# A change to a kernel

A Trainium2 kernel in Tile. Each change is traced through the code before it is run; then its result is given, and at the end why.

## The inputs

From the reference program:

~~~python
D_MODEL = 2048
BATCH = 1
SEQ = 256
DEPTH = 2
CHUNK = 64
Q_BLOCK = 128
N_MIXERS = 2
CONV_WIDTH = 31
N_HEADS = 16
QK_NOPE_DIM = 128
QK_ROPE_DIM = 64
V_HEAD_DIM = 128
Q_LORA_RANK = 512
KV_LORA_RANK = 512
D_FF = 4 * D_MODEL
ROPE_THETA = 10000.0
NORM_EPS = 1e-6
LN_EPS = 1e-5
N_CONV_LAYERS = (DEPTH + 1) // 2
N_MLA_LAYERS = DEPTH // 2
kernel_name = "hybrid_conformer_conv_mla_sqrelu_trunk"
_drawn_inputs = setup_inputs
def setup_inputs(seed: int = 0) -> dict:
    key = jax.random.key(seed)
    ks = iter(jax.random.split(key, 32))
    f32 = jnp.float32
    def dense(shape, fan_in):
        return jax.random.normal(next(ks), shape, f32) * (fan_in ** -0.5)
    def gain(shape):
        return 1.0 + 0.02 * jax.random.normal(next(ks), shape, f32)
    def bias(shape):
        return 0.02 * jax.random.normal(next(ks), shape, f32)
    Nc, Nm, D = N_CONV_LAYERS, N_MLA_LAYERS, D_MODEL
    x = jax.random.normal(next(ks), (BATCH, SEQ, D), f32)
    positions = jnp.broadcast_to(jnp.arange(SEQ, dtype=jnp.int32)[None, :], (BATCH, SEQ))
    return {
        "x": x,
        "positions": positions,
        "norm_mixer_g": gain((DEPTH, D)),
        "norm_mlp_g": gain((DEPTH, D)),
        "conv_w_pw1": dense((Nc, D, 2 * D), D),
        "conv_b_pw1": bias((Nc, 2 * D)),
        "conv_w_dw": dense((Nc, CONV_WIDTH, D), CONV_WIDTH),
        "conv_b_dw": bias((Nc, D)),
        "conv_ln_g": gain((Nc, D)),
        "conv_ln_b": bias((Nc, D)),
        "conv_w_pw2": dense((Nc, D, D), D),
        "conv_b_pw2": bias((Nc, D)),
        "mla_w_in": dense((Nm, D, Q_LORA_RANK + KV_LORA_RANK + QK_ROPE_DIM), D),
        "mla_q_norm_g": gain((Nm, Q_LORA_RANK)),
        "mla_kv_norm_g": gain((Nm, KV_LORA_RANK)),
        "mla_w_q_up": dense((Nm, Q_LORA_RANK, N_HEADS * (QK_NOPE_DIM + QK_ROPE_DIM)), Q_LORA_RANK),
        "mla_w_kv_up": dense((Nm, KV_LORA_RANK, N_HEADS * (QK_NOPE_DIM + V_HEAD_DIM)), KV_LORA_RANK),
        "mla_w_o": dense((Nm, N_HEADS * V_HEAD_DIM, D), N_HEADS * V_HEAD_DIM),
        "mlp_w1": dense((DEPTH, D, D_FF), D),
        "mlp_w2": dense((DEPTH, D_FF, D), D_FF),
        "final_norm_g": gain((D,)),
    }
def setup_inputs(seed=0):
    import zlib
    import numpy as np
    out = dict(_drawn_inputs(seed))
    spreads = {}
    factors = {'norm_mixer_g': 4.019,
     'conv_b_pw1': 4.105,
     'conv_ln_g': 3.94,
     'conv_ln_b': 4.626,
     'conv_b_pw2': 2.671,
     'mla_q_norm_g': 8.0,
     'mla_kv_norm_g': 8.0,
     'final_norm_g': 2.905}
    for name, (base, spread) in spreads.items():
        noise = np.random.default_rng([zlib.crc32(name.encode()), seed]).standard_normal(out[name].shape)
        drawn = base * np.exp(spread * noise) if base else spread * noise
        out[name] = __import__('jax').numpy.asarray(drawn.astype(out[name].dtype))
    for name, factor in factors.items():
        out[name] = (out[name] * factor).astype(out[name].dtype)
    return out
~~~

## The kernel

This version passes the check below. Parts that the changes do not touch are left out, as marked.

~~~python
import math
from contextlib import ExitStack
from fractions import Fraction
import concourse.bass as bass
import concourse.tile as tile
from concourse import mybir
from concourse._compat import with_exitstack
from concourse.masks import make_identity
F32 = mybir.dt.float32
F32R = mybir.dt.float32r
BF16 = mybir.dt.bfloat16
I32 = mybir.dt.int32
AF = mybir.ActivationFunctionType
ALU = mybir.AluOpType
AX = mybir.AxisListType
P = 128
D = 2048
KC = D // P
T = 2
S = T * P
FF = 4 * D
NB = 512
NNB = D // NB
W = 31
PAD = W - 1
H = 16
DN = 128
DR = 64
DV = 128
QR = 512
KR = 512
CHUNK = 64
HALVES = 2
PAD_CONST = 24
PAD_SMALL = 32
PAD_RIGHT = 48
PAD_KV = 8
PAD_O = 56
WB = 6
LOOK = WB // 2 - 1
LAST_PE = 22
SIDE = 2
LAST_SIDE = (3, 6, 4)
JOIN = 14
LEAD = 7
# ... lines 46 to 52 stand in the diff
LN_EPS = 1e-5
SCALE = (DN + DR) ** -0.5
NEG = -1.0e30
TWO_PI = 2.0 * math.pi
def two_pi_parts(n, bits=6):
    rest = Fraction("6.283185307179586476925286766559005768394338798750")
    parts, lsb = [], Fraction(1, 8)
    for _ in range(n):
        q = (rest // lsb) * lsb
        parts.append(float(q))
        rest -= q
        lsb /= 1 << bits
    return parts
PI_PARTS = two_pi_parts(9)
@with_exitstack
def trunk_kernel(
    ctx: ExitStack,
    tc: tile.TileContext,
    x: bass.AP,
    positions: bass.AP,
    norm_mixer_g: bass.AP,
    norm_mlp_g: bass.AP,
    conv_w_pw1: bass.AP,
    conv_b_pw1: bass.AP,
    conv_w_dw: bass.AP,
    conv_b_dw: bass.AP,
    conv_ln_g: bass.AP,
    conv_ln_b: bass.AP,
    conv_w_pw2: bass.AP,
    conv_b_pw2: bass.AP,
    mla_w_in: bass.AP,
    mla_q_norm_g: bass.AP,
    mla_kv_norm_g: bass.AP,
    mla_w_q_up: bass.AP,
    mla_w_kv_up: bass.AP,
    mla_w_o: bass.AP,
    mlp_w1: bass.AP,
    mlp_w2: bass.AP,
    final_norm_g: bass.AP,
    inv_freq: bass.AP,
    out: bass.AP,
):
    nc = tc.nc
    PSUM = bass.MemoryType.PSUM
    const = ctx.enter_context(tc.tile_pool(name="const", bufs=1))
    main = ctx.enter_context(tc.tile_pool(name="main", bufs=1))
    wpool = ctx.enter_context(tc.tile_pool(name="wpool", bufs=2))
    small = ctx.enter_context(tc.tile_pool(name="small", bufs=2))
    psum, psum_cx = {}, [ExitStack()]
    def repool(name, **banks):
        psum_cx[0].close()
        psum_cx[0] = ExitStack()
        psum.clear()
        for kind, n in banks.items():
            psum[kind] = psum_cx[0].enter_context(tc.tile_pool(name=kind + name, bufs=n, space=PSUM, reuse_waits="tile"))
    ctx.callback(lambda: psum_cx[0].close())
    const.tile([P, PAD_CONST], F32, name="pad_const")
    small.tile([P, PAD_SMALL], F32, tag="pad_small", name="pad_small", bufs=1)
    edge = ctx.enter_context(tc.tile_pool(name="edge", bufs=1, side="right"))
# ... lines 112 to 114 left out
    def nm(s):
        uid[0] += 1
        return f"{s}_{uid[0]}"
    def acc_tile():
        return psum["acc"].tile([P, NB], F32, tag="acc", name=nm("acc"))
    def tr_tile():
        return psum["tr"].tile([P, NB], F32, tag="tr", name=nm("tr")) if "tr" in psum else acc_tile()
    def load(srcs, nj):
        raw = wpool.tile([P, nj, sum(src.shape[-1] for src in srcs)], F32, tag="raw", name=nm("raw"), bufs=3)
        at = 0
        for src in srcs:
            nc.sync.dma_start(raw[:, :, at : at + src.shape[-1]], src)
            at += src.shape[-1]
        return raw
    def split_half(raw, h, eng):
        _, nj, cols = raw.shape
        js = slice(h * nj // 2, (h + 1) * nj // 2)
        hi = wpool.tile([P, nj // 2, cols], F32R, tag="hi", name=nm("hi"), bufs=WB)
        lo = wpool.tile([P, nj // 2, cols], F32R, tag="lo", name=nm("lo"), bufs=WB)
        nc.scalar.activation(hi, raw[:, js, :], AF.Copy)
        eng.tensor_tensor(lo, raw[:, js, :], hi.bitcast(F32), op=ALU.subtract)
        return hi, lo
    def split(raw, eng):
        half = raw.shape[1] // 2
        parts = [split_half(raw, h, eng) for h in range(2)]
        def at_j(j):
            hi, lo = parts[j // half]
            return hi[:, j % half, :], lo[:, j % half, :]
        return at_j
    def load_split(srcs, nj):
        return split(load(srcs, nj), nc.vector)
    def rows(w, k0, nk, c0, n):
        return w[k0 * P : (k0 + nk) * P, c0 : c0 + n].rearrange(
            "(j p) n -> p j n", p=P
        )
    def mm3(ps, sh, sl, mh, ml, start, stop):
        nc.tensor.matmul(ps, sh, mh, start=start, stop=False)
        nc.tensor.matmul(ps, sl, mh, start=False, stop=False)
        nc.tensor.matmul(ps, sh, ml, start=False, stop=stop)
    def hi_part(ps, hi, scale=1.0):
        nc.scalar.activation(hi, ps, AF.Copy, scale=scale)
    def lo_part(ps, hi, lo, scale=None):
        if scale is None:
            nc.vector.tensor_tensor(lo, ps, hi.bitcast(F32), op=ALU.subtract)
        else:
            nc.vector.scalar_tensor_tensor(
                out=lo, in0=ps, scalar=scale, in1=hi.bitcast(F32), op0=ALU.mult, op1=ALU.subtract
            )
    def rsqrt(ms, n, eps, name):
        v = small.tile([P, n], F32, tag=f"v{name}", name=nm("v"))
        y = small.tile([P, n], F32, tag=f"y{name}", name=nm("y"))
        t = small.tile([P, n], F32, tag=f"t{name}", name=nm("t"))
        nc.vector.tensor_scalar(v, ms, scalar1=eps, scalar2=None, op0=ALU.add)
        nc.scalar.activation(t, v, AF.Sqrt)
        nc.vector.reciprocal(y, t)
        nc.vector.scalar_tensor_tensor(out=t, in0=y, scalar=-0.5, in1=y, op0=ALU.mult, op1=ALU.mult)
        nc.vector.tensor_tensor(t, t, v, op=ALU.mult)
        nc.vector.scalar_tensor_tensor(out=y, in0=t, scalar=1.5, in1=y, op0=ALU.add, op1=ALU.mult)
        return y
    def warm(fn):
        w = small.tile([P, 1], F32, tag="warm", name=nm("warm"))
        nc.scalar.activation(w, ident[:, 0:1], fn)
    def keep_warm(src, n):
        pt = acc_tile()
        for i in range(n):
            nc.tensor.transpose(pt[:, i % 4 * P : (i % 4 + 1) * P], src, ident)
    def rms_rstd(ssq, n_parts, dim, name):
        ms = small.tile([P, T], F32, tag=f"ms{name}", name=nm("ms"))
        if n_parts > 1:
            nc.vector.tensor_reduce(ms, ssq, axis=AX.X, op=ALU.add)
            nc.vector.tensor_scalar(ms, ms, scalar1=1.0 / dim, scalar2=None, op0=ALU.mult)
        else:
            nc.vector.tensor_scalar(ms, ssq[:, :, 0], scalar1=1.0 / dim, scalar2=None, op0=ALU.mult)
        return rsqrt(ms, T, EPS, name)
    def to_T(src, k0, hi, lo, gain, pt=None):
        pt = pt if pt is not None else tr_tile()
        for j in range(2):
            for t in range(T):
                nc.tensor.transpose(
                    pt[:, j * S + t * P : j * S + (t + 1) * P],
                    src[:, t, (k0 + j) * P : (k0 + j + 1) * P],
                    ident,
                )
        ps = [pt[:, j * S : (j + 1) * S] for j in range(2)]
        for j in range(2):
            hi_part(ps[j], hi(k0 + j), gain[:, k0 + j : k0 + j + 1])
        for j in range(2):
            lo_part(ps[j], hi(k0 + j), lo(k0 + j), gain[:, k0 + j : k0 + j + 1])
    repool("c", acc=4, tr=1, sum=3)
    xs = main.tile([P, T, D], F32, name="xs")
    for h in range(2):
        for t in range(T):
            (nc.sync, nc.scalar)[t].dma_start(
                xs[:, t, h * (D // 2) : (h + 1) * (D // 2)],
                x[0, t * P : (t + 1) * P, h * (D // 2) : (h + 1) * (D // 2)],
# ... lines 210 to 214 left out
    def stage_rows(pool, srcs, queue):
        stage = pool.tile([P, P], F32, tag="stage", name=nm("stage"), bufs=6)
# ... lines 217 to 221 left out
    def turn(dst, stage):
        n = dst.shape[-1]
# ... lines 224 to 226 left out
    n_vecs, n_vecs2 = (sum(r for _, r in v) for v in (vec_rows, vec_rows2))
# ... lines 228 to 234 left out
    def right_pool(name, bufs):
        xt_cx[0].close()
        xt_cx[0] = ExitStack()
        return xt_cx[0].enter_context(tc.tile_pool(name=name, bufs=bufs, side="right", reuse_waits="tile"))
    ctx.callback(lambda: xt_cx[0].close())
    def open_xt(name):
        pool = right_pool(name, 1)
        xt[:] = [
            pool.tile([P, KC // NNB, 2 * S], F32R, name=nm("xt")) for _ in range(NNB)
        ]
    xhl = lambda k: xt[k // 4][:, k % 4, :]
    xh = lambda k: xhl(k)[:, :S]
    xl = lambda k: xhl(k)[:, S:]
    open_xt("xt0")
    scratch = main.tile([P, NB], F32, name="scratch")
    xh_kt = lambda k, t: xh(k)[:, t * P : (t + 1) * P]
    xl_kt = lambda k, t: xl(k)[:, t * P : (t + 1) * P]
    def residual_stage(last, gain, r_scale=None):
        ssq = small.tile([P, T, NNB], F32, tag="ssq", name=nm("ssq")) if last else None
        def add(n, ps, t):
            sl = slice(n * NB, (n + 1) * NB)
            if r_scale is None:
                nc.vector.tensor_tensor(xs[:, t, sl], ps[t], xs[:, t, sl], op=ALU.add)
            else:
                nc.vector.scalar_tensor_tensor(
                    out=xs[:, t, sl], in0=ps[t], scalar=r_scale[:, t : t + 1], in1=xs[:, t, sl],
                    op0=ALU.mult, op1=ALU.add,
                )
        def prepare(n, only=None):
            sl = slice(n * NB, (n + 1) * NB)
            if last:
                if gain is not None:
                    for j in range(2):
                        to_T(xs, 4 * n + 2 * j, xh, xl, gain)
                for t in range(T) if only is None else [only]:
                    nc.scalar.activation(scratch, xs[:, t, sl], AF.Square, accum_out=ssq[:, t, n : n + 1])
        return ssq, add, prepare
    def product_A(w, k_lo, nk, hi, lo, add, prepare, blocks=range(NNB), due=(), finish=None, before=None):
        due = list(due)
        for n in blocks:
            ps = [acc_tile() for _ in range(T)]
            n_end = 3 if finish is not None and n == blocks[-1] else 0
            wjs = []
            def products(u, t):
                for j in range(4):
                    k = 4 * u + j
                    mm3(ps[t], hi(k, t), lo(k, t), *wjs[u](j), k == 0, k == nk - 1)
            for u in range(nk // 4):
                wjs.append(load_split([rows(w, k_lo + 4 * u, 4, n * NB, NB)], 4))
                if u < nk // 4 - n_end:
                    for j in range(4):
                        k = 4 * u + j
                        for t in range(T):
                            mm3(ps[t], hi(k, t), lo(k, t), *wjs[u](j), k == 0, k == nk - 1)
                while due:
                    prepare(due.pop(0))
                if u == 0 and n_end:
                    before()
            if n_end:
                for t in range(T):
                    for u in range(nk // 4 - n_end, nk // 4):
                        products(u, t)
                    add(n, ps, t)
                    prepare(n, t)
                    finish(t)
            else:
                for t in range(T):
                    add(n, ps, t)
# ... lines 303 to 465 stand in the diff
        ln_g = vecs2[:, 0:KC]
        ln_b = vecs2[:, KC : 2 * KC]
        g_q = vecs2[:, 2 * KC : 2 * KC + QR // P]
        g_kv = vecs2[:, 2 * KC + QR // P :]
        NW = W * KC // 4
        w_dw = cv.tile([P, W * KC], F32, name="w_dw")
        vecs_rows = stage_rows(cv, vec_rows, nc.scalar)
        xn = cv.tile([P, T, D], F32, tag="tok", name="xn")
        b2 = cv.tile([P, D], F32, name="b2")
        cn = cv.tile([P, T, D], F32, tag="tok", name="cn")
        sh = cv.tile([P, KC, S], F32R, name="sh")
        sl_ = cv.tile([P, KC, S], F32R, name="sl_")
        stats = cv.tile([P, T, KC // 2, 6], F32, name="stats")
        UC = 2
        NU = UC * KC
        raws, wjs = {}, {}
        def conv_load(n):
            if n < NU:
                c, k = n // UC, n % UC * 8
                raws[n] = load(
                    [rows(conv_w_pw1[0], k, 8, c * P, P), rows(conv_w_pw1[0], k, 8, D + c * P, P)], 8
                )
            elif n < NU + KC // 2:
                raws[n] = load([rows(conv_w_pw2[0], 2 * (n - NU), 2, 0, 2 * NB)], 2)
        def conv_half(n, h):
            if n < NU + KC // 2:
                wjs[n, h] = split_half(raws[n], h, nc.gpsimd if 0 < n + h and (n, h) < (NU + 1, 1) else nc.vector)
        def conv_split(n):
            conv_half(n, 0)
            conv_half(n, 1)
        def conv_w(n, j):
            half = raws[n].shape[1] // 2
            hi, lo = wjs[n, j // half]
            return hi[:, j % half, :], lo[:, j % half, :]
        def conv_mm(c, k0, nk=4):
            for k in range(k0, k0 + nk):
                wh, wl = conv_w(UC * c + k // 8, k % 8)
                for b in range(2):
                    bs = slice(b * P, (b + 1) * P)
                    o = pss[c][b][:, :S]
                    nc.tensor.matmul(o, wh[:, bs], xh(k), start=k == 0, stop=False)
                    nc.tensor.matmul(o, wh[:, bs], xl(k), start=False, stop=False)
                    nc.tensor.matmul(o, wl[:, bs], xh(k), start=False, stop=k == KC - 1)
# ... lines 509 to 512 left out
        def sum_tile():
            return psum["sum"].tile([P, NB], F32, tag="sum", name=nm("sum"))
# ... lines 515 to 518 left out
        def glu(c):
            ub = ubs[c] = cv2.tile([P, PAD + S], F32, tag="ub", name=nm("ub"), bufs=3)
            (nc.vector if c == KC - 1 else nc.gpsimd).memset(ub[:, 0:PAD], 0.0)
            sg = cv2.tile([P, S], F32, tag="sg", name=nm("sg"), bufs=1)
            va, ga = pss.pop(c)
            nc.scalar.activation(sg, ga[:, :S], AF.Sigmoid, bias=b_pw1[:, KC + c : KC + c + 1])
            if c == KC - 1:
                nc.vector.scalar_tensor_tensor(
                    out=ub[:, PAD:], in0=va[:, :S], scalar=b_pw1[:, c : c + 1], in1=sg, op0=ALU.add, op1=ALU.mult
                )
            else:
                vb = cv2.tile([P, S], F32, tag="vb", name=nm("vb"), bufs=1)
                nc.scalar.activation(vb, va[:, :S], AF.Identity, bias=b_pw1[:, c : c + 1])
                nc.gpsimd.tensor_tensor(ub[:, PAD:], vb, sg, op=ALU.mult)
        def product(c, w):
            pr = cv2.tile([P, S], F32, tag="tp", name=nm("tp"), bufs=sum(LAST_SIDE))
            nc.scalar.activation(pr, ubs[c][:, w : w + S], AF.Copy, scale=tap(c, w))
            return pr
        def diag(c, w):
            dg = cv2.tile([P, P], F32, tag="dg", name=nm("dg"), bufs=LAST_PE)
            nc.scalar.activation(dg, ident, AF.Copy, scale=tap(c, w))
            return dg
        dgs, last_sum, turns = [], [], {}
        def last_products(w0, w1):
            for w in range(w0, w1):
# ... lines 544 to 546 left out
        def start_sum(c):
# ... lines 548 to 554 left out
            else:
                pcs[c] = acc_tile()[:, :S]
                o = sum_tile()[:, :S]
                last_sum.append(o)
# ... lines 559 to 562 left out
            left[c] = list(range(w + n, W))
            left[c].insert(min(JOIN, len(left[c]) - 1), None)
        def side_sum(c):
            ps = sides[c]
            step = 1
            while step < len(ps):
                for i in range(0, len(ps) - step, 2 * step):
                    nc.gpsimd.tensor_tensor(ps[i], ps[i], ps[i + step], op=ALU.add)
                step *= 2
        def dve_tap(c):
            w = left[c].pop(0)
            out = pcs[c]
            if w is None:
                nc.vector.tensor_tensor(out, out, sides[c][0], op=ALU.add)
                return
            if c == KC - 1 and w == LAST_PE + n_side(c):
                nc.vector.tensor_scalar(
                    out, ubs[c][:, w : w + S], scalar1=tap(c, w), scalar2=b_dw[:, c : c + 1],
                    op0=ALU.mult, op1=ALU.add,
                )
                return
            if not left[c]:
                if c == KC - 1:
                    half = cv2.tile([P, S], F32, tag="half", name=nm("half"), bufs=1)
                    nc.vector.scalar_tensor_tensor(
                        out=half, in0=ubs[c][:, w : w + S], scalar=tap(c, w), in1=out, op0=ALU.mult, op1=ALU.add
                    )
                    nc.vector.tensor_tensor(ca_part(c), last_sum[0], half, op=ALU.add)
                    return
                out = ca_part(c)
            nc.vector.scalar_tensor_tensor(
                out=out, in0=ubs[c][:, w : w + S], scalar=tap(c, w), in1=pcs[c], op0=ALU.mult, op1=ALU.add
            )
        def dve_taps(c, fill):
            n, last = 0, turns.get("last")
            lead = 0 if c in (0, KC - 1) else LEAD
            while sum(len(v) for v in left.values()) > rest(c):
# ... lines 600 to 613 left out
                last = turns["last"] = k
# ... lines 615 to 641 left out
        for i in range(4):
            w_rows.append(cv.tile([P, P], F32, tag="stage", name=nm("stage"), bufs=6))
# ... lines 644 to 648 left out
        with tc.manual_schedule():
# ... lines 650 to 654 left out
            for h in range(2):
                hs = slice(h * D // 2, (h + 1) * D // 2)
# ... lines 657 to 782 left out
            for m in range(NP):
# ... lines 784 to 787 left out
                for j in range(2):
                    k = 2 * m + j
                    wh, wl = conv_w(NU + m, j)
                    for b in range(2):
                        bs = slice(b * NB, (b + 1) * NB)
# ... lines 793 to 799 left out
                sl = slice(i * NB, (i + 1) * NB)
                nc.vector.tensor_tensor(xs[:, t, sl], xs[:, t, sl], b2[:, sl], op=ALU.add)
        ssq, add, prepare = residual_stage(True, g_mlp[0])
# ... lines 803 to 806 left out
    HR = DR // 2
    with tc.tile_pool(name="rt", bufs=1, reuse_waits="tile") as rt:
# ... lines 809 to 817 left out
        MAGIC = 1.5 * 2.0**23
# ... lines 819 to 822 left out
        def turns(dst, src, unit):
            nc.vector.tensor_scalar(
                dst, src, scalar1=1.0 / (TWO_PI * unit), scalar2=MAGIC, op0=ALU.mult, op1=ALU.add
# ... lines 826 to 857 left out
    ssq = mlp(0, ssq, g_mix[1])
    with ExitStack() as cx:
        at = cx.enter_context(tc.tile_pool(name="at", bufs=1, reuse_waits="tile"))
        at2 = cx.enter_context(tc.tile_pool(name="at2", bufs=2, reuse_waits="tile"))
        def rope(dst, src, t, nh, eng):
            a, b = src[:, :, 0:HR], src[:, :, HR:DR]
            cb = cos[:, t : t + 1, :].broadcast_to([P, nh, HR])
            sb = sin[:, t : t + 1, :].broadcast_to([P, nh, HR])
# ... lines 866 to 872 left out
        HG = 4
# ... lines 874 to 878 left out
        units, pieces = [], {}
        def unit(key, srcs, shape):
# ... lines 881 to 889 left out
        def q_units(g):
            hs = slice(g * HG, (g + 1) * HG)
# ... lines 892 to 906 left out
        raws, parts = {}, {}
        def u_load(n):
            if n < len(units):
                srcs, shape = units[n]
                raw = raws[n] = wpool.tile(shape, F32, tag="raw", name=nm("raw"), bufs=3)
# ... lines 912 to 919 left out
        def w_at(key, j):
            n = pieces[key]
            half = units[n][1][1] // 2
            hi, lo = parts[n, j // half]
# ... lines 924 to 974 left out
            return [gp[0].tile([P, HG, S], F32R, tag=tag + c, name=nm(tag + c)) for c in "hl"]
# ... lines 976 to 978 left out
        def kv_piece(g, i, c):
            key = ("kvu", g, i)
# ... lines 981 to 986 left out
            if c < 2:
                o = po[:, :S]
                ns = slice(c * (DN + DV), c * (DN + DV) + DN)
                for j in range(NJ):
                    wh, wl = w_at(key, j)
# ... lines 992 to 995 left out
            else:
# ... lines 997 to 999 left out
                for j in range(NJ):
                    wh, wl = (a.rearrange("p (h n) -> p h n", h=2)[:, :, DN:] for a in w_at(key, j))
                    mm3(o, kvh[:, j, ts], kvl[:, j, ts], wh, wl, j == 0, j == NJ - 1)
                nc.vector.tensor_copy(vvs[g][:, t, 2 * i * DV : 2 * (i + 1) * DV], po[:, : 2 * DV])
        def qn_piece(g, i):
            key = ("qn", g)
# ... lines 1006 to 1011 left out
            for j in range(NJ):
                wh, wl = w_at(key, j)
# ... lines 1014 to 1017 left out
        def qp_piece(g, t):
            key = ("qp", g)
# ... lines 1020 to 1022 left out
            for j in range(NJ):
                wh, wl = w_at(key, j)
# ... lines 1025 to 1029 left out
            hl = qps[g, t] = at2.tile([P, HG, 2, DR], F32R, tag="qhl", name=nm("qhl"))
# ... lines 1031 to 1043 left out
        def qp_turn(g, m):
# ... lines 1045 to 1054 left out
            hs = slice(2 * m, 2 * m + 2)
# ... lines 1056 to 1115 left out
        def o_piece(k):
# ... lines 1117 to 1120 left out
            wh, wl = w_at(("o", m), j)
            for b in range(2):
                bs = slice(b * NB, (b + 1) * NB)
                for t in range(T):
                    mm3(ps_o[b][t], oh_kt(k, t), ol_kt(k, t), wh[:, bs], wl[:, bs], k == 0, k == H - 1)
        with tc.manual_schedule():
# ... lines 1127 to 1133 left out
            ps = [[acc_tile() for _ in range(2)] for _ in range(T)]
            for k in range(KC):
# ... lines 1136 to 1140 left out
                wh, wl = w_at(("kv", u), j)
# ... lines 1142 to 1150 left out
            ps = [acc_tile() for _ in range(T)]
            for k in range(KC):
# ... lines 1153 to 1156 left out
                wh, wl = w_at(("q", u), j)
# ... lines 1158 to 1212 left out
            for g in range(NG):
                for i in range(HG):
                    h = g * HG + i
                    n = -(-len(work) // (HG - i))
                    todo, work = work[:n], work[n:]
# ... lines 1218 to 1245 left out
        ssq, add, prepare = residual_stage(True, g_mlp[1])
# ... lines 1247 to 1255 left out
    def gained(t, n):
        sl = slice(n * NB, (n + 1) * NB)
        nc.vector.tensor_tensor(xs[:, t, sl], xs[:, t, sl], fin["g"][:, sl], op=ALU.mult)
    def finish(ssq, t):
        v = small.tile([P, 1], F32, tag="msf", name=nm("ms"))
        w = small.tile([P, 1], F32, tag="wsf", name=nm("ws"))
        y = small.tile([P, 1], F32, tag="ysf", name=nm("ys"))
        q = small.tile([P, 1], F32, tag="qsf", name=nm("qs"))
        n = NNB - 1
        nc.vector.scalar_tensor_tensor(
            out=part[t], in0=ssq[:, t, n : n + 1], scalar=1.0 / D, in1=part[t], op0=ALU.mult, op1=ALU.add
        )
        n = NNB - 2
        nc.vector.tensor_scalar(v, ssq[:, t, n : n + 1], scalar1=1.0 / D, scalar2=part[t], op0=ALU.mult, op1=ALU.add)
        nc.scalar.activation(w, v, AF.Sqrt)
        nc.vector.reciprocal(y, w)
        nc.vector.scalar_tensor_tensor(out=q, in0=y, scalar=v, in1=y, op0=ALU.mult, op1=ALU.mult)
        nc.vector.tensor_scalar(q, q, scalar1=-0.5, scalar2=1.5, op0=ALU.mult, op1=ALU.add)
        nc.vector.tensor_tensor(y, y, q, op=ALU.mult)
        for n in range(NNB):
            ob = xs[:, t, n * NB : (n + 1) * NB]
            if n >= NNB // 2:
                nc.vector.scalar_tensor_tensor(
                    out=ob, in0=ob, scalar=y, in1=fin["g"][:, n * NB : (n + 1) * NB], op0=ALU.mult, op1=ALU.mult
                )
            else:
                nc.scalar.activation(ob, ob, AF.Copy, scale=y)
            nc.sync.dma_start(out[0, t * P : (t + 1) * P, n * NB : (n + 1) * NB], ob)
    part = []
    def before(ssq):
        for t in range(T):
            m = small.tile([P, 1], F32, tag="msp", name=nm("msp"))
            nc.vector.tensor_reduce(m, ssq[:, t, : NNB // 2], axis=AX.X, op=ALU.add)
            nc.vector.tensor_scalar(m, m, scalar1=1.0 / D, scalar2=EPS, op0=ALU.mult, op1=ALU.add)
            part.append(m)
            for n in range(NNB // 2):
                gained(t, n)
# ... lines 1293 to 1298 left out
def kernel(**inputs):
# ... lines 1300 to 1306 left out
    for name, a in given.items():
        arrays[f"in_{name}"] = a
        args.append(nc.dram_tensor(f"in_{name}", a.shape, mybir.dt.from_np(a.dtype), kind="ExternalInput").ap())
    args.append(nc.dram_tensor("out_0", (1, S, D), F32, kind="ExternalOutput").ap())
# ... lines 1311 to 1314 left out
~~~

## The check

Each version is built for the chip and then run in the instruction-level simulator with its race detector on. The run must end, and the outputs must be finite and agree with the reference within bounds. A version can fail by a data race, a semaphore race, a deadlock, NaN or inf, wrong values, a read of memory that it has not written, or a refusal by the build. The simulator fills memory that was never written with NaN and refuses most reads of bytes that still belong to an earlier tile. Tile gives a tile its slot at its first write; tiles of one tag take their slots in the order in which the code first writes them, while other ready work may be reordered; a deadlock over slots is found when the kernel is built.

## Change 1, to the kernel above

~~~diff
--- before.py
+++ after.py
@@ -46,7 +46,7 @@
 REST = (16, 18, 22)
 LAST_REST = (20, 17, 0)
 FILL_AT = (5, 15)
-SEVENS = (0, 2, 4, 6, 8, 10, 12)
+SEVENS = (1, 3, 5, 7, 9, 11, 12)
 N_WARM = 14
 N_WARM_LN = (8, 26, 14)
 EPS = 1e-6
@@ -303,163 +303,272 @@
                 due.append(n)
         while due:
             prepare(due.pop(0))
-    def split_part(src, eng):
-        _, nj, cols = src.shape
-        hi = wpool.tile([P, nj, cols], F32R, tag="hi", name=nm("hi"), bufs=WB)
-        lo = wpool.tile([P, nj, cols], F32R, tag="lo", name=nm("lo"), bufs=WB)
-        nc.scalar.activation(hi, src, AF.Copy)
-        eng.tensor_tensor(lo, src, hi.bitcast(F32), op=ALU.subtract)
-        return hi, lo
     NPAIR = FF // P // HALVES // 2
-    seven = lambda p: p in SEVENS
-    LAST_SEVEN = max(p for p in range(NPAIR) if seven(p))
+    LAST_SEVEN = max(SEVENS)
+    N_SEVEN = len(SEVENS)
     A11, A22, A12, S3, S1, S2, S4 = range(7)
-    def down(w, k_lo, hs, xs_add, prepare, pre, mp, finish=None, before=None):
-        for n2 in range(NNB // 2):
+    class Unit:
+        def __init__(self, src, nj, chunks):
+            self.src, self.nj, self.chunks = src, nj, chunks
+    class Chunk:
+        def __init__(self, prep, run, after=(), flush=False):
+            self.prep, self.run, self.after, self.flush = prep, run, after, flush
+    def hi_lo(n):
+        return [wpool.tile([P, n, NB], F32R, tag=c, name=nm(c), bufs=WB) for c in ("hi", "lo")]
+    def split_into(parts, src):
+        nc.scalar.activation(parts[0], src, AF.Copy)
+        nc.vector.tensor_tensor(parts[1], src, parts[0].bitcast(F32), op=ALU.subtract)
+    def stream(units, todo):
+        raws, parts, late = {}, {}, []
+        def start(u):
+            if u < len(units):
+                raws[u] = load([units[u].src], units[u].nj)
+        chunks = [(u, c) for u, unit in enumerate(units) for c in range(len(unit.chunks))]
+        done = [0]
+        def prep():
+            n = done[0]
+            if n == len(chunks):
+                return
+            done[0] += 1
+            u, c = chunks[n]
+            held = late[:]
+            late.clear()
+            if units[u].chunks[c].flush:
+                while held:
+                    held.pop(0)()
+            more = units[u].chunks[c].prep(raws[u], parts.setdefault(u, {}))
+            if more is not None:
+                late.append(more)
+            for fn in held:
+                fn()
+            if c == units[u].last_read:
+                start(u + 3)
+        for u in range(3):
+            start(u)
+        for n, (u, c) in enumerate(chunks):
+            while done[0] < min(n + WB, len(chunks)):
+                prep()
+                if todo:
+                    todo.pop(0)()
+            if done[0] == len(chunks):
+                while late:
+                    late.pop(0)()
+            chunk = units[u].chunks[c]
+            chunk.run(parts[u])
+            todo += chunk.after
+        while todo:
+            todo.pop(0)()
+    def mlp(layer, ssq, next_gain, finish=None, before=None, last_w1=None):
+        w1, w2 = mlp_w1[layer], mlp_w2[layer]
+        units, nkh = [], FF // P // HALVES
+        r2 = small.tile([P, T], F32, tag="r2", name=nm("r2"))
+        out_ssq, pre = [], []
+        def up_unit(hs, c0, u, ps, after):
+            def chunk(h):
+                def prep(raw, parts):
+                    parts[h] = hi_lo(2)
+                    split_into(parts[h], raw[:, 2 * h : 2 * h + 2, :])
+                def run(parts):
+                    if not ps:
+                        ps.extend(acc_tile() for _ in range(4))
+                    wh, wl = parts.pop(h)
+                    for j in range(2):
+                        k = 4 * u + 2 * h + j
+                        for b in range(4):
+                            bs = slice(b * P, (b + 1) * P)
+                            nc.tensor.matmul(ps[b], wh[:, j, bs], xhl(k), start=k == 0, stop=False)
+                            nc.tensor.matmul(ps[b][:, :S], wl[:, j, bs], xh(k), start=False, stop=k == KC - 1)
+                return Chunk(prep, run, after if h == 1 else [])
+            unit = Unit(rows(w1, 4 * u, 4, c0, NB), 4, [chunk(h) for h in range(2)])
+            unit.last_read = 1
+            return unit
+        def up_steps(mp, hs, p, ps, b2):
+            held = {}
+            def square():
+                v = mp.tile([P, 2, S], F32, tag="v", name=nm("v"), bufs=2)
+                for b in range(2):
+                    nc.scalar.activation(v[:, b, :], ps[2 * b2 + b][:, S:], AF.Copy)
+                for b in range(2):
+                    nc.vector.tensor_tensor(v[:, b, :], ps[2 * b2 + b][:, :S], v[:, b, :], op=ALU.add)
+                if p in SEVENS:
+                    f = mp.tile([P, 8, P], F32, tag="W", name=nm("W"), bufs=1)
+                    nc.vector.scalar_tensor_tensor(
+                        out=f[:, 0:4, :].rearrange("p (b t) n -> p b (t n)", b=2), in0=v, scalar=0.0, in1=v,
+                        op0=ALU.max, op1=ALU.mult,
+                    )
+                    nc.gpsimd.tensor_tensor(
+                        f[:, 4:6, :], f[:, 0:1, :].broadcast_to([P, 2, P]), f[:, 1:3, :], op=ALU.subtract
+                    )
+                    nc.gpsimd.tensor_tensor(f[:, 6, :], f[:, 1, :], f[:, 5, :], op=ALU.subtract)
+                    nc.gpsimd.tensor_tensor(f[:, 7, :], f[:, 3, :], f[:, 6, :], op=ALU.subtract)
+                    held["src"], shape, tag, n = f[:, 1:8, :], [P, 7, P], "s", N_SEVEN
+                else:
+                    nc.vector.scalar_tensor_tensor(out=v, in0=v, scalar=0.0, in1=v, op0=ALU.max, op1=ALU.mult)
+                    held["src"], shape, tag, n = v, [P, 2, S], "g", NPAIR - N_SEVEN
+                held["hl"] = [mp.tile(shape, F32R, tag=tag + c, name=nm(tag + c), bufs=n) for c in "hl"]
+            def part():
+                hs[p] = held["hl"]
+                split_into(hs[p], held["src"])
+            return square, part
+        def down_units(mp, hs, hf, n2):
+            last = hf == HALVES - 1
+            nssq, _, prepare = residual_stage(last, next_gain, r2)
+            if last:
+                if not out_ssq:
+                    out_ssq.append(nssq)
+                nssq = out_ssq[0]
             na, nb = 2 * n2, 2 * n2 + 1
             banks, seen = {}, set()
             outs = {(1, nb): "P2", (1, na): "Q3", (0, nb): "P4", (0, na): "Q0"}
+            tail = last and n2 == NNB // 2 - 1 and finish is not None
+            kept = []
+            def xs_add(n, src, t):
+                sl = slice(n * NB, (n + 1) * NB)
+                nc.vector.scalar_tensor_tensor(
+                    out=xs[:, t, sl], in0=src, scalar=r2[:, t : t + 1], in1=xs[:, t, sl], op0=ALU.mult, op1=ALU.add
+                )
             def mm(name, sh, sl, mh, ml, stop):
                 if name not in banks:
                     banks[name] = acc_tile()
                 mm3(banks[name], sh, sl, mh, ml, name not in seen, stop)
                 seen.add(name)
-            def plain(p, parts, n, t):
-                for k in range(2):
-                    wh, wl = parts[k]
-                    gh, gl = (a[:, k, t * P : (t + 1) * P] for a in hs[p])
-                    bs = slice((n - na) * NB, (n - na + 1) * NB)
-                    mm(outs[t, n], gh, gl, wh[:, 0, bs], wl[:, 0, bs], p == NPAIR - 1 and k == 1)
+            def plain(p, k, part, n, t):
+                gh, gl = (a[:, k, t * P : (t + 1) * P] for a in hs[p])
+                bs = n - na
+                mm(outs[t, n], gh, gl, part[0][:, bs, :], part[1][:, bs, :], p == NPAIR - 1 and k == 1)
             def early():
                 s1, s5 = (mp.tile([P, NB], F32, tag="v", name=nm("v"), bufs=2) for _ in range(2))
                 uv = mp.tile([P, 2, NB], F32, tag="W", name=nm("W"), bufs=1)
                 u, v = uv[:, 0, :], uv[:, 1, :]
-                nc.scalar.activation(s1, banks["P1"], AF.Copy)
-                nc.scalar.activation(s5, banks["Q5"], AF.Copy)
-                nc.vector.tensor_tensor(u, s1, banks["Q6"], op=ALU.subtract)
-                nc.vector.tensor_tensor(v, u, banks["Q7"], op=ALU.subtract)
-                xs_add(nb, s1, 1)
-                xs_add(nb, v, 0)
-                nc.gpsimd.tensor_tensor(u, s5, u, op=ALU.subtract)
-                nc.gpsimd.tensor_tensor(v, s5, v, op=ALU.subtract)
-                xs_add(na, u, 1)
-                xs_add(na, v, 0)
-            last = finish is not None and n2 == NNB // 2 - 1
-            kept = []
-            for p in range(NPAIR):
-                raw = load([rows(w, k_lo + 2 * p, 2, na * NB, 2 * NB)], 2)
-                if seven(p):
-                    x = raw.rearrange("p j (b n) -> p (j b) n", b=2)
-                    tt = mp.tile([P, 2, NB], F32, tag="T", name=nm("T"), bufs=1)
-                    nc.vector.tensor_tensor(tt, x[:, 0:1, :].broadcast_to([P, 2, NB]), x[:, 1:3, :], op=ALU.add)
-                    one = split_part(x[:, 1:2, :], nc.vector)
-                    t13 = split_part(tt, nc.vector)
-                    for i in range(2):
-                        nc.vector.tensor_tensor(tt[:, i, :], tt[:, 0, :], x[:, 2 + i, :], op=ALU.add)
-                    two = split_part(x[:, 2:4, :], nc.vector)
-                    t24 = split_part(tt, nc.vector)
-                    gh, gl = hs[p]
-                    for name, f, part, i in (
-                        ("P1", A11, one, 0), ("Q5", S1, t13, 0), ("Q7", S3, t13, 1), ("Q6", S2, t24, 0),
-                        ("P4", A22, t24, 1), ("P2", A12, two, 1), ("Q3", S4, two, 0),
-                    ):
-                        mm(name, gh[:, f, :], gl[:, f, :], part[0][:, i, :], part[1][:, i, :],
-                           p == LAST_SEVEN and name in ("P1", "Q5", "Q6", "Q7"))
-                    if p == LAST_SEVEN:
-                        early()
-                else:
-                    parts = [split_half(raw, h, nc.vector) for h in range(2)]
-                    if last and p > LAST_SEVEN:
-                        kept.append((p, parts))
-                    else:
-                        for t in range(T):
-                            for n in (na, nb):
-                                plain(p, parts, n, t)
-                    if p > LAST_SEVEN and pre:
-                        prepare(pre.pop(0))
-            if last:
-                before()
+                def first():
+                    nc.scalar.activation(s1, banks["P1"], AF.Copy)
+                    nc.scalar.activation(s5, banks["Q5"], AF.Copy)
+                    nc.vector.tensor_tensor(u, s1, banks["Q6"], op=ALU.subtract)
+                    nc.vector.tensor_tensor(v, u, banks["Q7"], op=ALU.subtract)
+                def second():
+                    xs_add(nb, s1, 1)
+                    xs_add(nb, v, 0)
+                    nc.gpsimd.tensor_tensor(u, s5, u, op=ALU.subtract)
+                    nc.gpsimd.tensor_tensor(v, s5, v, op=ALU.subtract)
+                def third():
+                    xs_add(na, u, 1)
+                    xs_add(na, v, 0)
+                return [first, second, third]
+            def end():
+                for t, n in ((0, nb), (1, nb), (1, na), (0, na)):
+                    xs_add(n, banks[outs[t, n]], t)
+                if last:
+                    pre.extend((prepare, n) for n in (na, nb))
+            def finale():
+                before(nssq)
                 for t in range(T):
                     for n in (nb, na):
                         for p, parts in kept:
-                            plain(p, parts, n, t)
+                            for k in range(2):
+                                plain(p, k, parts[k], n, t)
                         xs_add(n, banks[outs[t, n]], t)
                         prepare(n, t)
-                    finish(t)
-            else:
-                for t, n in ((0, nb), (1, nb), (1, na), (0, na)):
-                    xs_add(n, banks[outs[t, n]], t)
-                pre += [na, nb]
-        if finish is None:
-            while pre:
-                prepare(pre.pop(0))
-    def mlp(layer, ssq, next_gain, finish=None, before=None, last_w1=None):
+                    finish(nssq, t)
+            def next_prepare():
+                if pre:
+                    fn, n = pre.pop(0)
+                    fn(n)
+            def plain_unit(p):
+                def chunk(k):
+                    def prep(raw, parts):
+                        parts[k] = hi_lo(2)
+                        split_into(parts[k], raw[:, k, :].rearrange("p (b n) -> p b n", b=2))
+                    def run(parts):
+                        if tail and p > LAST_SEVEN:
+                            if k == 0:
+                                kept.append((p, parts))
+                            if p == NPAIR - 1 and k == 1:
+                                finale()
+                            return
+                        for t in range(T):
+                            for n in (na, nb):
+                                plain(p, k, parts[k], n, t)
+                    after = []
+                    if k == 1 and p > LAST_SEVEN + 1:
+                        after = [next_prepare]
+                    if k == 1 and p == NPAIR - 1 and not tail:
+                        after = after + [end]
+                    return Chunk(prep, run, after)
+                return [chunk(k) for k in range(2)], 1
+            def seven_unit(p):
+                x, tt = [], []
+                gh_gl = lambda f: (a[:, f, :] for a in hs[p])
+                def run(names):
+                    def fn(parts):
+                        for name, f, key, i in names:
+                            part = parts[key]
+                            mm(name, *gh_gl(f), part[0][:, i, :], part[1][:, i, :],
+                               p == LAST_SEVEN and name in ("P1", "Q5", "Q6", "Q7"))
+                    return fn
+                def one(raw, parts):
+                    x.append(raw.rearrange("p j (b n) -> p (j b) n", b=2))
+                    tt.append(mp.tile([P, 2, NB], F32, tag="T", name=nm("T"), bufs=1))
+                    parts["one"] = hi_lo(1)
+                    nc.vector.tensor_tensor(
+                        tt[0], x[0][:, 0:1, :].broadcast_to([P, 2, NB]), x[0][:, 1:3, :], op=ALU.add
+                    )
+                    split_into(parts["one"], x[0][:, 1:2, :])
+                def two(raw, parts):
+                    parts["two"] = hi_lo(2)
+                    split_into(parts["two"], x[0][:, 2:4, :])
+                def t13(raw, parts):
+                    parts["t13"] = hi_lo(2)
+                    split_into(parts["t13"], tt[0])
+                    for i in range(2):
+                        nc.vector.tensor_tensor(tt[0][:, i, :], tt[0][:, 0, :], x[0][:, 2 + i, :], op=ALU.add)
+                def t24(raw, parts):
+                    parts["t24"] = hi_lo(2)
+                    return lambda: split_into(parts["t24"], tt[0])
+                return [
+                    Chunk(one, run([("P1", A11, "one", 0)]), flush=True),
+                    Chunk(two, run([("Q3", S4, "two", 0), ("P2", A12, "two", 1)])),
+                    Chunk(t13, run([("Q5", S1, "t13", 0), ("Q7", S3, "t13", 1)])),
+                    Chunk(
+                        t24, run([("Q6", S2, "t24", 0), ("P4", A22, "t24", 1)]),
+                        [lambda: todo_early()] if p == LAST_SEVEN else [],
+                    ),
+                ], 2
+            def todo_early():
+                todo[:0] = early()
+            made = []
+            for p in range(NPAIR):
+                chunks, last_read = seven_unit(p) if p in SEVENS else plain_unit(p)
+                unit = Unit(rows(w2, hf * nkh + 2 * p, 2, na * NB, 2 * NB), 2, chunks)
+                unit.last_read = last_read
+                made.append(unit)
+            return made
         with ExitStack() as cx:
             mp = cx.enter_context(tc.tile_pool(name=f"mp{layer}", bufs=1, reuse_waits="tile"))
-            nkh = FF // P // HALVES
-            r2 = small.tile([P, T], F32, tag="r2", name=nm("r2"))
-            nssq = None
+            todo = []
+            def norm():
+                r = rms_rstd(ssq, NNB, D, "n")
+                nc.vector.tensor_tensor(r2, r, r, op=ALU.mult)
             for hf in range(HALVES):
-                hs = []
+                hs = {}
                 for g in range(nkh // 4):
-                    ps = [acc_tile() for _ in range(4)]
-                    c0 = (hf * nkh + 4 * g) * P
+                    ps = []
                     for u in range(KC // 4):
-                        wj = load_split([rows(mlp_w1[layer], 4 * u, 4, c0, NB)], 4)
-                        for j in range(4):
-                            k = 4 * u + j
-                            wh, wl = wj(j)
-                            for b in range(4):
-                                bs = slice(b * P, (b + 1) * P)
-                                nc.tensor.matmul(ps[b], wh[:, bs], xhl(k), start=k == 0, stop=False)
-                                nc.tensor.matmul(ps[b][:, :S], wl[:, bs], xh(k), start=False, stop=k == KC - 1)
-                    for b2 in range(2):
-                        p = 2 * g + b2
-                        v = mp.tile([P, 2, S], F32, tag="v", name=nm("v"), bufs=2)
-                        for b in range(2):
-                            o = ps[2 * b2 + b]
-                            nc.scalar.activation(v[:, b, :], o[:, S:], AF.Copy)
-                            nc.vector.tensor_tensor(v[:, b, :], o[:, :S], v[:, b, :], op=ALU.add)
-                        if seven(p):
-                            f = mp.tile([P, 8, P], F32, tag="W", name=nm("W"), bufs=1)
-                            nc.vector.scalar_tensor_tensor(
-                                out=f[:, 0:4, :].rearrange("p (b t) n -> p b (t n)", b=2), in0=v, scalar=0.0, in1=v,
-                                op0=ALU.max, op1=ALU.mult,
-                            )
-                            nc.gpsimd.tensor_tensor(
-                                f[:, 4:6, :], f[:, 0:1, :].broadcast_to([P, 2, P]), f[:, 1:3, :], op=ALU.subtract
-                            )
-                            nc.gpsimd.tensor_tensor(f[:, 6, :], f[:, 1, :], f[:, 5, :], op=ALU.subtract)
-                            nc.gpsimd.tensor_tensor(f[:, 7, :], f[:, 3, :], f[:, 6, :], op=ALU.subtract)
-                            src, shape, tag = f[:, 1:8, :], [P, 7, P], "s"
-                            n_tag = sum(seven(q) for q in range(NPAIR))
-                        else:
-                            nc.vector.scalar_tensor_tensor(out=v, in0=v, scalar=0.0, in1=v, op0=ALU.max, op1=ALU.mult)
-                            src, shape, tag = v, [P, 2, S], "g"
-                            n_tag = sum(not seven(q) for q in range(NPAIR))
-                        gh, gl = (
-                            mp.tile(shape, F32R, tag=tag + c, name=nm(tag + c), bufs=n_tag) for c in "hl"
-                        )
-                        nc.scalar.activation(gh, src, AF.Copy)
-                        nc.vector.tensor_tensor(gl, src, gh.bitcast(F32), op=ALU.subtract)
-                        hs.append((gh, gl))
-                if hf == 0:
-                    r = rms_rstd(ssq, NNB, D, "n")
-                    nc.vector.tensor_tensor(r2, r, r, op=ALU.mult)
-                if hf == HALVES - 1 and last_w1 is not None:
-                    last_w1()
-                nssq, _, prepare = residual_stage(hf == HALVES - 1, next_gain, r2)
-                def xs_add(n, src, t):
-                    sl = slice(n * NB, (n + 1) * NB)
-                    nc.vector.scalar_tensor_tensor(
-                        out=xs[:, t, sl], in0=src, scalar=r2[:, t : t + 1], in1=xs[:, t, sl], op0=ALU.mult, op1=ALU.add
-                    )
-                down(
-                    mlp_w2[layer], hf * nkh, hs, xs_add, prepare if hf == HALVES - 1 else lambda *a: None, [], mp,
-                    finish=(lambda t: finish(nssq, t)) if finish is not None and hf == HALVES - 1 else None,
-                    before=lambda: before(nssq),
-                )
-            return nssq
+                        after = []
+                        if u == KC // 4 - 1:
+                            (sa, pa), (sb, pb) = (up_steps(mp, hs, 2 * g + b2, ps, b2) for b2 in range(2))
+                            after = [sa, sb, pa, pb]
+                            if g == nkh // 4 - 1 and hf == 0:
+                                after.append(norm)
+                            if g == nkh // 4 - 1 and hf == HALVES - 1 and last_w1 is not None:
+                                after.append(last_w1)
+                        units.append(up_unit(hs, (hf * nkh + 4 * g) * P, u, ps, after))
+                for n2 in range(NNB // 2):
+                    units += down_units(mp, hs, hf, n2)
+            with tc.manual_schedule():
+                stream(units, todo)
+            for fn, n in pre:
+                fn(n)
+            return out_ssq[0]
     with ExitStack() as cx:
         cv = cx.enter_context(tc.tile_pool(name="cv", bufs=1, reuse_waits="tile"))
         cv2 = cx.enter_context(tc.tile_pool(name="cv2", bufs=2, reuse_waits="tile"))
~~~

### Trace

1. The diff in order.
 - `SEVENS` becomes `(1, 3, 5, 7, 9, 11, 12)`: which pairs use the seven-product form.
 - `split_part`, `seven` and `down` go. `LAST_SEVEN` = 12, `N_SEVEN` = 7, `NPAIR` = 8192/128/2/2 = 16.
 - `Unit`, `Chunk`, `hi_lo` (tags "hi"/"lo", 6 slots), `split_into` and `stream` (tag "raw", 3 slots; `late`, `todo`) come in.
 - `mlp` is rebuilt from `up_unit`, `up_steps` (tags "v" 2, "W" 1, "s"/"g"), `down_units` (PSUM tag "acc"; tags "T", "v", "W"; `small` tag "ssq") and `finale`.
 - Everything is issued under `tc.manual_schedule()`, then `for fn, n in pre: fn(n)` and `return out_ssq[0]`.

2. hi/lo slots. Before chunk n runs, `while done[0] < min(n + WB, len(chunks))` prepares up to chunk n+5. Run 0 has chunks 0..5 written, 6 tiles. At run n, chunk n+5 needs a slot, and chunk n-1 has already run. The t24 chunk m only returns a lambda, so it is written after chunk m+1's pair, at run m-4. Live then are m-4..m+1, six in all. Slots come from a free pool, so the swapped order does not exceed the count.
 At the tail, `kept` holds p = 13, 14, 15 with two chunks each, which makes 6 pairs, and no chunk follows. The count fits.

3. raw slots. `start(u + 3)` follows the chunk numbered `last_read`. For a seven unit that is 2 (t13), whose `x[0][:, 2 + i, :]` is the last read of raw; t24 reads only `tt[0]`. For up and plain units it is chunk 1 of 2. Every reader of raw u is issued before its slot is asked for again.

4. Do "T" or "W", with one slot each, lock up? Pairs 11 and 12 are adjacent sevens. Chunk `one` of 12 has `flush=True`, so the held split of 11's tt is issued before the new tt is written.
 For "W", a group holds pairs 2g and 2g+1: (0,1), ..., (10,11), (12,13), (14,15). Each has at most one seven, so `[sa, sb, pa, pb]` writes at most one f and `part` reads it before the next group. The new `SEVENS` closes that question.

5. PSUM. The `repool` before `mlp` is among lines left out. The removed `down` already had eight named banks live together (P1, Q5, Q6, Q7, P2, Q3, P4, Q0). In the new order, the next group takes 4 while the previous group's 4 await `sa`/`sb`. At the join of n2 = 0 and 1, P1, Q5, Q6, Q7 are free after `first` and the old outs wait for `end`, again 4 + 4. The shown demand is eight, no larger than before.

6. Who writes ssq? `down_units` runs once per n2, and each time does `nssq, _, prepare = residual_stage(last, next_gain, r2)`. With last true, that function creates a new tile: `ssq = small.tile([P, T, NNB], F32, tag="ssq", ...)`. Its `prepare` closes over that tile with `accum_out=ssq[:, t, n : n + 1]`.
 For hf = 1, n2 = 0, tile X is made and `out_ssq.append(nssq)` stores X; `prepare` writes X columns 0 and 1. For hf = 1, n2 = 1, tile Y is made. `nssq = out_ssq[0]` rebinds only the local name to X; `prepare` still writes Y, columns 2 and 3. Does any line write X columns 2 and 3? `pre.extend((prepare, n) for n in (na, nb))` with na, nb = 2, 3 uses the second closure, so it writes Y. Nothing else names X.

7. Who reads X columns 2 and 3? Layer 0 returns `out_ssq[0]` = X at `ssq = mlp(0, ssq, g_mix[1])`. The removed code made one `residual_stage` per half and covered n = 0..3 in one tile. The consumer of layer 0's ssq is in omitted lines, so it is left aside. In layer 1 the read is printed: `finish` takes `ssq[:, t, n : n + 1]` with n = `NNB - 1` = 3 and then n = 2, from the X passed as `finish(nssq, t)`. Those bytes are never written under X, on any schedule.

8. Are X columns 0 and 1 written before `before(nssq)`? In the tail, the last six chunks are p13k0 to p15k1. At n = len-6 the last `prep()` happens and one `todo` entry is popped, `todo_early`, which inserts first, second, third. For n > len-6, `done[0]` equals `len(chunks)`, the while body does not run, and nothing is popped.
 The `next_prepare` entries come from p14k1 and p15k1, after the last pop. `end` of n2 = 0 filled `pre` with (prepare, 0) and (prepare, 1), but nothing drains it before `finale()` runs inside p15k1.
 So `nc.vector.tensor_reduce(m, ssq[:, t, : NNB // 2], ...)` in `before` is issued ahead of the first write to X: X is read before it has any written byte.

9. A value fault sits beside it. first, second and third are likewise left until `while todo` after the loop, so their `xs_add` contributions land after `finish` has issued the output DMAs. The outputs would lack them. This comes after the unwritten reads.

10. New operands. The Pool subtractions use `f`, `s5`, `u`, `v`, all SBUF; PSUM banks are read by ScalarE and VectorE only. `nc.vector.tensor_tensor(v[:, b, :], ps[..][:, :S], v[:, b, :])` has one PSUM input, which the Trainium skill's PSUM page allows for VectorE (at most one tensor input from PSUM). No hardware refusal appears here.

11. Weighing. Slots, raws and banks balance in the printed lines, so no deadlock is expected. Two certain faults concern ssq: columns 2 and 3 of the returned tile are never written, and in layer 1 the tile is read before any write. Both are reads of unwritten tile bytes. The cause, and a refusal when the slot once held an earlier ssq, point to an unwritten read. The late `early` steps rank after them. Forecast: failure by a read of memory never written under that tile.

Verdict before the run: it reads memory that it has not written, or goes out of bounds (chance of passing: 3 in 100).

### Result

The version read memory that it had not written, or went out of bounds.

~~~text
RuntimeError: Attempt to read data for sbuf tensor ssq_476_3871 (id: 411) accessed memory that's partially uninitialized
~~~

## Trying a fix

Steps 6 and 7, with step 8 in the tail, found this: the partially uninitialized `ssq_476_3871` fits the tile kept in `out_ssq`. A repair needs one stage per `mlp`, and `finale` must first issue queued early steps and prepares, which also covers step 9.

~~~diff
--- before.py
+++ after.py
@@ -413,9 +413,8 @@
         def down_units(mp, hs, hf, n2):
             last = hf == HALVES - 1
-            nssq, _, prepare = residual_stage(last, next_gain, r2)
             if last:
                 if not out_ssq:
-                    out_ssq.append(nssq)
-                nssq = out_ssq[0]
+                    out_ssq.append(residual_stage(True, next_gain, r2))
+                nssq, _, prepare = out_ssq[0]
             na, nb = 2 * n2, 2 * n2 + 1
             banks, seen = {}, set()
@@ -461,4 +460,8 @@
                     pre.extend((prepare, n) for n in (na, nb))
             def finale():
+                while todo:
+                    todo.pop(0)()
+                while pre:
+                    next_prepare()
                 before(nssq)
                 for t in range(T):
@@ -569,5 +572,5 @@
             for fn, n in pre:
                 fn(n)
-            return out_ssq[0]
+            return out_ssq[0][0]
     with ExitStack() as cx:
         cv = cx.enter_context(tc.tile_pool(name="cv", bufs=1, reuse_waits="tile"))
~~~

All four column blocks now go to the one tile that is returned, and `before` follows the prepares of blocks 0 and 1, whose squares need `xs` before `gained` scales it. The drained early steps free four banks and use the two "v" slots and one "W" slot, all idle by then. No tile is added. The remaining risk is a second fault in left-out lines, such as `last_w1` or the calls, or a wrong value that the read hid. Chance of passing: 88 in 100.

The patched version passed the check.

The run confirms that one stage per `mlp` and the drain in `finale` together pass; the patched version was not run on a chip. The patch cures the fault and keeps the streamed form. The drain fixes only the issue order in the tail, where the old order read too early; no run tested that hunk alone. The message bears out steps 6 and 7 only: its tile belongs to layer 0, so step 8's read had not been reached.

## Why change 1 failed

The rule, that the bytes this read covers must be written before it, comes from the message; the missing writer follows from the code. Before the change, each half made one `residual_stage`, so one `prepare` filled all four columns of the tile that was handed on, and it did so for blocks 0 and 1 before `before` ran. A chip would be harmed (not run): in the tile that layer 0 returns, half the sums of squares would be whatever the slot held.

The trace in hindsight. Step 6 decided it: two closures, one returned tile. Step 7 set layer 0 aside because its consumer is left out, and took the read printed in layer 1. Layer 0's stream alone names 320 up-tiles, 64 down raws and 368 down hi/lo tiles, 752 in all, before layer 1 makes its `ssq`; so tile 476 is not layer 1's; the stages before layer 0's `mlp` are outside the diff, so it is layer 0's, and that read came first. The reading line is left out; likely it is the reduction over `NNB` columns. The cause is the same.

Step 6, "Nothing else names X", is false: `before(nssq)`, `finish(nssq, t)` and `return out_ssq[0]` name it too, all to read it; no other line writes it.

Step 2 is too general where it has every t24 split written after the pair of chunk m+1. For pair 11 the next chunk is the `one` of pair 12 with `flush=True`, so the held split is written first, as step 4 says. The count of six still holds.

Steps 8 and 9 hold on recount: the last pop is at n = len-6. The failing run did not show these faults; the patched version has neither, since `finale` drains `todo` and `pre` before it calls `before(nssq)`. Step 5 rested on a left-out `repool`; the patched version's run supports its balance.

To carry over. When a helper that allocates a tile and returns a closure writing it moves into a function called several times, check that each part that is later read is written by a closure over that same tile; rebinding the returned name does not redirect the closure.
